# A change to a kernel

A Trainium2 kernel in raw Bass. Each change is traced through the code before it is run; then its result is given, and at the end why.

## The inputs

From the reference program:

~~~python
D_MODEL = 1024
BATCH = 1
SEQ = 256
DEPTH = 1
MEM_LEN = 256
HEAD_DIM = 64
LRU_WIDTH = D_MODEL // 2
LRU_BLOCKS = 8
LRU_BLOCK_W = LRU_WIDTH // LRU_BLOCKS
CONV_W = 4
LRU_C = 8.0
MOBA_HEADS = 4
MOBA_WIDTH = MOBA_HEADS * HEAD_DIM
MOBA_BLOCK = 256
MOBA_TOPK = 3
Q_CHUNK = 128
MEM_HEADS = 4
MEM_WIDTH = MEM_HEADS * HEAD_DIM
MIX_WIDTH = LRU_WIDTH + MOBA_WIDTH + MEM_WIDTH
IN_WIDTH = 2 * LRU_WIDTH + 3 * MOBA_WIDTH + MEM_WIDTH
D_FF = ((8 * D_MODEL // 3 + 127) // 128) * 128
NORM_EPS = 1e-6
DEPTH_2 = 2
CHUNK = 64
Q_BLOCK = 128
EPS = 1e-6
MAX_OFFSET = 4096
HG_HEADS = 4
HG_DK = 128
HG_DV = 128
HG_WIDTH = HG_HEADS * HG_DV
MLA_HEADS = 8
MLA_NOPE = 64
MLA_ROPE = 32
MLA_V = 64
MLA_Q_LORA = 384
MLA_KV_LORA = 256
MLA_DQK = MLA_NOPE + MLA_ROPE
MLA_WIDTH = MLA_HEADS * MLA_V
ROPE_BASE = 10000.0
N_EXPERTS = 16
N_GROUPS = 4
EXPERTS_PER_GROUP = N_EXPERTS // N_GROUPS
TOPK_GROUPS = 1
TOP_K = 2
D_EXPERT = 512
IN_COLS = int(sum(IN_SIZES))
_drawn_inputs = setup_inputs
def setup_inputs(seed=0):
    out = dict(first_inputs(seed))
    for name, value in second_inputs(seed + 1).items():
        if name != "x":
            out[name + "_2"] = value
    return out
def setup_inputs(seed=0):
    import zlib
    import numpy as np
    out = dict(_drawn_inputs(seed))
    spreads = {}
    factors = {'ffn1_norm': 3.167,
     'mix_norm': 4.784,
     'mem_norm': 8.0,
     'lru_a_b': 27.211,
     'lru_x_b': 21.348,
     'moba_q_norm': 6.528,
     'moba_k_norm': 4.124,
     'mem_q_norm': 5.165,
     'mem_k_norm': 8.0,
     'ffn2_norm': 3.191,
     'norm1_g_2': 4.068,
     'hg_lb_logits_2': 4.631,
     'hg_norm_g_2': 29.069,
     'q_norm_g_2': 21.704,
     'kv_norm_g_2': 19.268,
     'final_g_2': 8.724,
     'lru_conv_b': 3.359,
     'norm2_g_2': 8.0,
     'router_bias_2': 8.0}
    for name, (base, spread) in spreads.items():
        noise = np.random.default_rng([zlib.crc32(name.encode()), seed]).standard_normal(out[name].shape)
        drawn = base * np.exp(spread * noise) if base else spread * noise
        out[name] = __import__('jax').numpy.asarray(drawn.astype(out[name].dtype))
    for name, factor in factors.items():
        out[name] = (out[name] * factor).astype(out[name].dtype)
    return out
~~~

## The kernel

This version passes the check below. Parts that the changes do not touch are left out, as marked.

~~~python
from contextlib import ExitStack
import numpy as np
import concourse.bass as bass
from concourse import mybir
F32 = mybir.dt.float32
F32R = mybir.dt.float32r
I32 = mybir.dt.int32
U8 = mybir.dt.uint8
ALU = mybir.AluOpType
ACT = mybir.ActivationFunctionType
AX = mybir.AxisListType
P = 128
SEQ = 256
T = SEQ // P
D = 1024
KC = D // P
# ... lines 17 to 19 left out
LC = LW // P
LRU_C = 8.0
DFF = 2816
LAYERS = 2
HGH, DK = 4, 128
QL, KVL, ROPE, NOPE, MV = 384, 256, 32, 64, 64
MH = 8
DQK = NOPE + ROPE
NE, NG, EPG, DE = 16, 4, 4, 512
CHUNK = 64
FB = 256
RING = 6
TILE = 2048
# ... lines 33 to 43 left out
HALF, QUART = P // 2, P // 4
WIDE = (3, 6, 9, 12)
NARROW = tuple(p for p in range(1, NE) if p not in WIDE)
QUARTER = (2, 5, 8, 11, 14, 15)
# ... lines 48 to 53 stand in the diff
    off = {"gate": 0, "up": 1}[kind]
    return off if c == 0 else 3 * c - 1 + off
def build(nc, a):
    ctx = ExitStack()
    with ctx:
        def sb(name, shape, dt=F32):
            return ctx.enter_context(nc.sbuf_tensor("sb_" + name, shape, dt))
        def sem(name):
            return ctx.enter_context(nc.semaphore(name))
        bank = [ctx.enter_context(nc.psum_tensor(f"bank{i}", [P, 512], F32)) for i in range(8)]
# ... lines 64 to 69 stand in the diff
        small_a = sb("small_a", [P, 2, 512])
        small_b_at = nc.sbuf_base
# ... lines 72 to 84 left out
        lbc = sb("lbc", [P, 8, HGH])
# ... lines 86 to 92 left out
        ranks = sb("ranks", [P, 3, NE])
        rank = ranks[:, 0, :]
        router = sb("router", [P, KC, 32])
        rbias = sb("rbias", [P, NE])
        fits = sb("fits", [P, 8], I32)
        by_slot = sb("by_slot", [P, 8])
        w_slot = by_slot[:, 0:1]
# ... lines 100 to 104 left out
        def view(at, *shape):
            n = int(np.prod(shape))
            assert at + n <= ARENA, (at, shape)
            v = arena[:, at:at + n]
            if len(shape) == 2:
                v = v.rearrange("p (a b) -> p a b", b=shape[1])
            if len(shape) == 3:
                v = v.rearrange("p (a b c) -> p a b c", b=shape[1], c=shape[2])
            if len(shape) == 4:
                v = v.rearrange("p (a b c d) -> p a b c d", b=shape[1], c=shape[2], d=shape[3])
            return v
        def rounded(name, at, *shape):
            assert at + int(np.prod(shape)) <= ARENA
            return nc.alloc_sbuf_tensor_at("sb_" + name, [P, *shape], F32R, offset=arena_at + 4 * at)
        def over(name, at, *shape):
            return nc.alloc_sbuf_tensor_at("sb_" + name, [P, *shape], F32R, offset=at)
        w_hi = rounded("w_hi", 10240, 2, TILE)
        w_lo = over("w_lo", ring_at, RING, TILE)
        hT_hi = over("hT_hi", hT_at, KC, SEQ)
# ... lines 124 to 147 left out
        xl = view(19456, LC, SEQ + 4)
# ... lines 149 to 151 left out
        lt = view(2048, LC, SEQ)
        lt2 = view(3072, LC, SEQ)
        gel = view(5120, LC, SEQ)
# ... lines 155 to 207 left out
        key = view(7424, NE)
# ... lines 209 to 216 left out
        moe_hi = rounded("moe_hi", 10240, 3, TILE)
# ... lines 218 to 224 left out
        posT = rounded("posT", 18432, SEQ)
        pos_bc = view(18688, NE, SEQ)
        pick = rounded("pick", 22784, T, PICKS)
        rt = dist[:, :, :].rearrange("p t (a b) -> p (t a) b", b=T * NE)
        slot_no = view(24064, T * NE)
        before = view(24096, P)
        slot_row = view(24224, PICKS)
        pick_own = view(24224, T, P)
        off_f = view(24880, 2, NE)
# ... lines 234 to 240 stand in the diff
            return P if e in WIDE else QUART if e in QUARTER else HALF
# ... lines 242 to 248 left out
        rows, row_loads = {}, []
        def param(tile, name, ap, n):
            at = sum(v[2] for v in rows.values() if v[0] == tile)
# ... lines 252 to 278 left out
        def col(name, i=0, n=1):
            tile, at, _ = rows[name]
            return pcol[:, tile, at + i:at + i + n]
        stream, place, total = [], {}, 0
# ... lines 283 to 314 left out
        for l in range(LAYERS):
# ... lines 316 to 336 left out
            expert_tiles(f"moe.{l}", in_rows(a["w_gate_2"][l]), in_rows(a["w_up_2"][l]), by_expert(a["w_down_2"][l]))
        class Signals(dict):
            def __missing__(self, name):
# ... lines 340 to 362 stand in the diff
                return FIRST.index(kind)
            if e == 1 and kind in FIRST[0:4]:
                return 6 + FIRST.index(kind)
            if kind in ("d0", "d1"):
                return 6 * NE - 2 + ("d0", "d1").index(kind) if e == NE - 1 else 10 + 6 * (e - 1) + ORDER.index(kind)
            return 10 + 6 * (e - 2) + ORDER.index(kind)
        def wide_tile(kind, e):
            return 6 * WIDE.index(e) + FIRST.index(kind)
        def ring_tile(buf, pos, kind):
            w = buf[:, pos % buf.shape[1], :]
            return w.rearrange("p (k n) -> p k n", n=kind)
# ... lines 374 to 390 left out
        def _(sp):
            sp.dma_start(x[:, :, :], a["x"][0].rearrange("(t p) d -> p t d", p=P)).then_inc(s["x_in"], 16)
            sp.wait_ge(s["zeroed"], 1)
# ... lines 394 to 404 stand in the diff
                    sp.dma_start(prow[heads_row + r:heads_row + r + 1, 1, half * HD:(half + 1) * HD],
                                 a[name]).then_inc(s["rows_in_hw"], 16)
            for l in range(LAYERS):
                sp.dma_start(abrow[0:48, l, :], a["ada_b_2"][l].rearrange("(r c) -> r c", c=P)).then_inc(s["rows_in_hw"], 16)
            for entry in stream:
# ... lines 410 to 413 left out
                if len(entry) == 4:
                    _, gate, up, down = entry
# ... lines 416 to 419 left out
                    load(pos + 1, half(gate, 0, 0))
                    load(pos + 2, half(gate, 0, 1))
# ... lines 422 to 428 stand in the diff
                        load(pos + tile_of("g0", p), half(gate, e, 0), i, STEP)
                        load(pos + tile_of("g1", p), half(gate, e, 1), i, STEP)
                        load(pos + tile_of("u1", p), half(up, e, 1), i, STEP)
                    def down_up(p, e, e_before, i=0):
                        load(pos + tile_of("u0", p), half(up, e, 0), i, STEP)
# ... lines 434 to 442 stand in the diff
                        third = expert_at(3, i)
# ... lines 444 to 453 left out
                _, n, gate, up, down = entry
                layer = ("ffn1", "ffn2").index(entry[0])
                ada_w = a["ada_w_2"][layer].rearrange("(k p) n -> p k n", p=P)
                def ada_load(g, j, i=0):
# ... lines 458 to 466 left out
                    dst = ada_in[:, j % 2, 0:src.shape[1] * src.shape[2]].rearrange("p (k n) -> p k n", n=src.shape[2])
                    sp.dma_start(dst, src).then_inc(ada_full[j % 2], 16)
                def step(i, c, first=False):
# ... lines 470 to 494 left out
        def _(pool):
            done = [0]
            def link(ins):
                done[0] += 1
                ins.then_inc(s["pool_chain"], 1)
                pool.wait_ge(s["pool_chain"], done[0])
# ... lines 501 to 538 left out
            for column, n in ((half_col, HALF), (quarter_col, QUART)):
                for g in range(P // n):
# ... lines 541 to 551 stand in the diff
            upper = []
# ... lines 553 to 566 left out
            for l in range(LAYERS):
                pool.wait_ge(s["x"], 16 + 8 * l)
                pool.iota(slot_row, [[1, PICKS]], base=1, channel_multiplier=0, allow_small_or_imprecise_dtypes=True)
# ... lines 570 to 575 stand in the diff
                pool.wait_ge(s["xn_hi"], l + 1)
                by_row = xn[:, :, :].rearrange("p t (h q k) -> p (t h) k q", h=2, k=4)
                hi, lo = [z[:, :, :].rearrange("p t (h k q) -> p (t h) k q", h=2, k=4) for z in xn_parts]
                pool.tensor_tensor(lo, by_row, hi.bitcast(F32), ALU.subtract).then_inc(s["xn_lo"], 1)
            pool.dma_start(fin, a["final_g_2"].partition_broadcast(P)).then_inc(s["small_loads"], 16)
        @block.scalar
        def _(act):
# ... lines 583 to 597 left out
            def rows(t):
                norms[0] += 1
                act.wait_ge(s["inv"], norms[0])
                c = slice(512, D)
                A(xn[:, t, c], x[:, t, c], ACT.Copy, scale=stat[:, 4, t:t + 1]).then_inc(s["xn_act"], 1)
# ... lines 603 to 619 left out
            def turn(run, dst, scale, bias):
# ... lines 621 to 626 left out
            def every_token(l):
                pos0 = place[f"moe.{l}"]
                def step(e, i=0):
# ... lines 630 to 642 left out
            def turn_parts(run, scale, ks=range(KC)):
                for k in ks:
# ... lines 645 to 647 left out
                    if k % 2:
                        ins.then_inc(s["hT_hi"], 1)
            def turn_parts_biased(run, scale, bias):
                for k in range(KC):
# ... lines 652 to 655 left out
                    if k % 2:
# ... lines 657 to 663 stand in the diff
                    A(mix_hi(name)[:, c], ring[:, pos % RING, c], ACT.Copy).then_inc(s["mix_hi"], 1)
            def ffn_begin(name, halves=(0, 1)):
                pos = place[name]
                act.wait_ge(ring_full[pos % RING], 16 * (pos // RING + 1))
                for half in halves:
                    c = slice(half * TILE // 2, (half + 1) * TILE // 2)
                    A(w_hi[:, 0, c], ring[:, pos % RING, c], ACT.Copy).then_inc(s["w_hi"], 1)
            def ffn(name, n, base, between=None):
                pos0 = place[name]
# ... lines 673 to 681 left out
                    act.wait_ge(tiles_used, RING * i + (pos0 + ffn_pos(n, "gate", c) + 1))
# ... lines 683 to 688 left out
                def step(i, c):
# ... lines 690 to 707 left out
            def sparse(l):
                pos0 = place[f"moe.{l}"]
                def consumed(kind, e, i=0):
# ... lines 711 to 724 stand in the diff
                      bias=modp[:, 0, k:k + 1]).then_inc(s["xg_act"], 1)
                def window(e, i=0):
                    off = act.value_load(order_i[0:1, 1, bass.ds(TURN * i + e, 1)], min_val=0, max_val=T * SEQ)
                    act.wait_ge(s["w_psum"], TURN * i + (NE * l + e))
                    if e in WIDE:
                        A(pick_own, pick[:, :, bass.ds(off, P)].bitcast(F32), ACT.Copy).then_inc(s["pick_own"], 1)
                        A(xw_parts[0][:, :, :], xg[:, :, bass.ds(off, P)], ACT.Copy)
                        A(xw_wide, xg[:, :, bass.ds(off, P)], ACT.Copy).then_inc(s["wide_in"], 1)
# ... lines 733 to 854 left out
# ... lines 855 to 873 stand in the diff
# ... lines 874 to 880 left out
# ... lines 881 to 888 stand in the diff
            A(v2[:, 0], two[2], ACT.Copy).then_inc(s["v_out"], 1)
# ... lines 890 to 892 left out
            for r in range(8):
# ... lines 894 to 914 stand in the diff
# ... lines 915 to 920 left out
            A(mixT[:, 6:8, :], PV_BANK[1][:, :].rearrange("p (a c) -> p a c", a=2), ACT.Copy).then_inc(s["mix_heads"], 1)
# ... lines 922 to 928 stand in the diff
# ... lines 929 to 931 left out
            for l in range(LAYERS):
# ... lines 933 to 994 left out
                for n, L in enumerate(LEVELS):
# ... lines 996 to 1001 left out
                    dst = hf[:, :, :].rearrange("p h s -> p (h s)").rearrange("p (m two c) -> p m two c", two=2, c=L)
# ... lines 1003 to 1071 left out
        @block.tensor
# ... lines 1073 to 1079 stand in the diff
            def turn(ks=range(KC), by_row=False):
# ... lines 1081 to 1085 left out
                for t, k in order:
                    pe.wait_ge(s["xn"], T * (turns[0] - 1) + t + 1 + (turns[0] > 1))
# ... lines 1088 to 1165 left out
            def rows_product(pos, lhs, out, start, stop, i=0, by_quarter=False):
# ... lines 1167 to 1175 left out
                ins.then_inc(tiles_used, 1)
            def every_token(l):
                pos0 = place[f"moe.{l}"]
                def rows(kind, e, out, kh, i=0):
                    at = pos0 + tile_of(kind, e)
                    landed(at, i)
                    w = slot_view(at, 512)
# ... lines 1183 to 1193 stand in the diff
                def gate_up(e, i=0):
                    rows("g0", e, bank[4:6], 0, i)
                    rows("g1", e, bank[4:6], 1, i)
                    rows("u1", e, bank[6:8], 1, i)
                rows("u0", 0, bank[6:8], 0)
                gate_up(0)
# ... lines 1200 to 1210 stand in the diff
                h_parts = (hT_hi, hT_lo)
                hid_parts = (hid_hi, hid_lo)
                def parts(i, q, kind):
                    pe.wait_ge(s["w_lo"], RING * i + (3 * base + q + 1))
                    return ring_tile(w_hi, q, kind), ring_tile(w_lo, pos0 + q, kind)
                def first(i, c, early=False):
# ... lines 1217 to 1259 left out
            def sparse(l):
                pos0 = place[f"moe.{l}"]
                W6 = 6 * len(WIDE)
                def gather():
                    pe.wait_ge(s["routed"], 3 * l + 1)
                    pe.wait_ge(s["xn_hi"], l + 1)
                    pe.wait_ge(s["xn_lo"], l + 1)
# ... lines 1267 to 1270 left out
                        ins.then_inc(s["gathered"], 1)
# ... lines 1272 to 1282 stand in the diff
                            pe.wait_ge(s["narrow_in"], 2 * i + (len(NARROW) * l + NARROW.index(e) + 1))
                        else:
                            pe.wait_ge(s["xg_act"], (KC // 2) * l + 2 * kh + 2)
                            pe.wait_ge(s["xg_dve"], (KC // 2) * l + 2 * kh + 2)
                        w = whole(kind, e, 512, i)
                        m, xw = slots_of(e), input_of(e)
                        for k in range(4):
                            for c in range(P // m):
                                ins = mm(out[c * m:(c + 1) * m, 0:4 * m], xw[:, 4 * kh + k, :],
                                         w[:, k, c * 4 * m:(c + 1) * 4 * m], start=kh == 0 and k == 0, stop=kh == 1 and k == 3)
                        ins.then_inc(tiles_used, 1)
                        return
                    pe.wait_ge(s["wide_lo"], i + (len(WIDE) * l + WIDE.index(e) + 1))
                    w = parts(kind, e, 512, i)
                    for k in range(4):
                        for m, (xp, wp) in enumerate(PARTS):
                            ins = mm(out[:, :], xw_parts[xp][:, 4 * kh + k, 0:P], w[wp][:, k, :],
                                     start=kh == 0 and k == 0 and m == 0, stop=kh == 1 and k == 3 and m == 2)
                    ins.then_inc(tiles_used, 1)
# ... lines 1302 to 1316 left out
                def down(e, i=0):
                    pe.wait_ge(s["m_hid_hi"], TURN * i + (NE * l + e + 1))
                    if e not in WIDE:
                        if e in QUARTER:
                            for kh, kind in enumerate(("d0", "d1")):
                                w = whole(kind, e, 1024, i)
                                for kk in range(2):
                                    for c in range(4):
                                        ins = mm(bank[6][c * QUART:(c + 1) * QUART, 0:SEQ],
                                                 hidT_quarter[:, (2 * kh + kk) * QUART:(2 * kh + kk + 1) * QUART],
                                                 w[:, kk, c * SEQ:(c + 1) * SEQ], start=kh == 0 and kk == 0, stop=kh == 1 and kk == 1)
                                ins.then_inc(tiles_used, 1)
                            return
                        h = hidT_half.rearrange("p (j s) -> p j s", j=2)
                        for kh, kind in enumerate(("d0", "d1")):
                            w = whole(kind, e, 1024, i)
                            for kk in range(2):
                                for c in range(2):
                                    ins = mm(bank[6][c * HALF:(c + 1) * HALF, :], h[:, kk, kh * HALF:(kh + 1) * HALF],
                                             w[:, kk, c * 512:(c + 1) * 512], start=kh == 0 and kk == 0, stop=kh == 1 and kk == 1)
                            ins.then_inc(tiles_used, 1)
                        return
                    pe.wait_ge(s["m_hid_lo"], i + (len(WIDE) * l + WIDE.index(e) + 1))
                    h = [z.rearrange("p (k s) -> p k s", k=4) for z in (hidT_hi, hidT_lo)]
                    for kh, kind in enumerate(("d0", "d1")):
                        w = parts(kind, e, 1024, i)
                        for kk in range(2):
                            for m, (hp, wp) in enumerate(PARTS):
                                for half in range(2):
                                    ins = mm(bank[6 + half][:, :], h[hp][:, 2 * kh + kk, :], w[wp][:, kk, half * 512:(half + 1) * 512],
                                             start=kh == 0 and kk == 0 and m == 0, stop=kh == 1 and kk == 1 and m == 2)
                        ins.then_inc(tiles_used, 1)
# ... lines 1349 to 1391 left out
                def gate_up(e, i=0):
                    pe.wait_ge(s["w_slot"], TURN * i + (NE * l + e + 1))
                    rows("g0", e, bank[4], 0, i)
                    rows("g1", e, bank[4], 1, i)
                    rows("u1", e, bank[5], 1, i)
                def expert(e, i=0):
                    rows("u0", e, bank[5], 0, i)
                    weights(e, i)
                    down(e - 1, i)
                    gate_up(e, i)
                    scatter(e - 1, i)
                    turn_hidden(e, i)
# ... lines 1404 to 1496 left out
            def scores(att):
                for t in range(T):
# ... lines 1499 to 1503 left out
                                     qkT[par * HD:(par + 1) * HD, 2 * att + 1, pair, 0:keys], start=True, stop=True)
# ... lines 1505 to 1516 stand in the diff
                             xb[:, c, :], start=True, stop=True)
# ... lines 1518 to 1532 stand in the diff
            pe.wait_ge(s["att_bank"], 2)
            for h in range(4):
                for t in range(T):
                    for kb in range(T):
                        ins = tr(PT_BANK[1][h][:, kb * SEQ + t * P:kb * SEQ + (t + 1) * P],
# ... lines 1538 to 1544 stand in the diff
            ins.then_inc(s["att_pT"], 1)
# ... lines 1546 to 1787 left out
        def _(v):
            done = [0]
            def link(ins):
                done[0] += 1
                ins.then_inc(s["dve_chain"], 1)
                v.wait_ge(s["dve_chain"], done[0])
# ... lines 1794 to 1904 left out
            def ffn(name, n, base, between=(), behind=KC):
                pos0 = place[name]
                def split(i, q):
                    for half in range(2):
                        v.wait_ge(s["w_hi"], 2 * RING * i + (2 * (3 * base + q) + half + 1))
                        c = slice(half * TILE // 2, (half + 1) * TILE // 2)
                        slot = (pos0 + q) % RING
# ... lines 1912 to 1916 left out
                    v.wait_ge(tiles_used, RING * i + (pos0 + ffn_pos(n, "up", c) + 1))
# ... lines 1918 to 1940 left out
                def step(i, c, meanwhile=lambda n: None):
# ... lines 1942 to 1969 left out
# ... lines 1970 to 1980 stand in the diff
                    ts(xg[:, k, 0:2 * SEQ], IN_BANK[k][:, :], modp[:, 1, k:k + 1], modp[:, 0, k:k + 1], M, AD)\
                        .then_inc(s["xg_dve"], 1)
                def wide_input(e, i=0):
                    v.wait_ge(s["wide_in"], i + (len(WIDE) * l + WIDE.index(e) + 1))
                    tt(xw_parts[1][:, :, :], xw_wide, xw_parts[0][:, :, :].bitcast(F32), ALU.subtract).then_inc(s["wide_lo"], 1)
                def weights(e, i=0):
                    v.wait_ge(s["w_psum"], TURN * i + (NE * l + e + 1))
                    cp(w_slot, bank[4][:, 0:1]).then_inc(s["w_slot"], 1)
# ... lines 1989 to 2173 left out
            def taps(j):
# ... lines 2175 to 2182 left out
                else:
# ... lines 2184 to 2190 stand in the diff
            link(tt(lruc[:, 4, :], lruc[:, 3, :], lruc[:, 3, :], M))
# ... lines 2192 to 2196 left out
            link(stt(lruc[:, 5, :], lruc[:, 6, :], 2.0, lruc[:, 7, :], M, AD))
# ... lines 2198 to 2204 stand in the diff
            link(sum_squares(2, 2))
            inverse_root(16, HD, lambda: taps(2), first=16)
# ... lines 2207 to 2223 left out
            for t in range(T):
                v.wait_ge(s["att_s"], t + 1)
                for par in range(2):
                    for pair in range(2):
                        r = 8 + 2 * (2 * pair + par) + t
                        ins = v.tensor_reduce(stat[:, 7, r:r + 1], S_BANK[1][2 * t + par][:, pair * SEQ:(pair + 1) * SEQ], AX.X, ALU.max)
            link(ins)
# ... lines 2231 to 2237 stand in the diff
            ins.then_inc(s["att_p"], 1)
            by_t = att_p[0].rearrange("p (h t) c -> p h t c", t=T)
            neg_top, sums, top, inv_sum = [stat[:, n, 0:8].rearrange("p (h t) -> p h t", t=T) for n in (4, 5, 7, 6)]
            for t in range(T):
# ... lines 2242 to 2248 left out
                v.wait_ge(s["att_bank"], t + 1)
# ... lines 2250 to 2256 stand in the diff
                    ins = ts(by_t[:, h, t, 0:keys], by_t[:, h, t, 0:keys], inv_sum[:, h, t:t + 1], None, M)
            ins.then_inc(s["att_p"], 1)
            v.wait_ge(s["att_pT"], 1)
# ... lines 2260 to 2273 stand in the diff
            link(tt(li[:, :, :], li[:, :, :], lt[:, :, :], M))
            link(v.tensor_tensor_scan(lt_flat, a_flat,
                                      li[:, :, :].rearrange("p c s -> p (c s)"), 0.0, M, AD))
            tt(mixT[:, 0:4, :], lt[:, :, :], gel[:, :, :], M).then_inc(s["mix_step_dve"], 1)
# ... lines 2278 to 2287 left out
            for l in range(LAYERS):
# ... lines 2289 to 2558 left out
                tt(r(15), r(13), mx.unsqueeze(2).broadcast_to([P, T, NE]), M).then_inc(s["combine"], 1)
                v.wait_ge(s["counts"], run)
# ... lines 2561 to 2577 stand in the diff
                link(v.tensor_reduce(own2[:, 1, :], rows3(own), AX.X, AD))
                link(tt(own2[:, 2, :], own2[:, 1, :], own2[:, 0, :], ALU.subtract))
# ... lines 2580 to 2590 left out
                ts(turned_order, ranks[:, 2, :], own_rank, None, ALU.is_equal).then_inc(s["routed"], 1)
                def order_row(src):
                    v.wait_ge(s["pos_turned"], 3 * l + 1)
                    cp(order_i[0:1, :, :].rearrange("p a e -> p (a e)"), src[0:1, 0:2 * NE]).then_inc(s["order"], 1)
                v.wait_ge(s["fits"], run)
                fits_ = v.value_load(fits[0:1, 0:1], min_val=0, max_val=1)
# ... lines 2597 to 2602 stand in the diff
                    cp(combT[:, :], bank[2][0:NE, 0:SEQ]).then_inc(s[f"full_dve.{l}"], 1)
                    v.wait_ge(s[f"full_pe.{l}"], 2)
                    for n in range(4, 8):
# ... lines 2606 to 2612 stand in the diff
                        for name, n in SLOT_COUNTS["v"]:
# ... lines 2614 to 2616 left out
            v.wait_ge(s["xn"], 17)
# ... lines 2618 to 2638 left out
~~~

## The check

Each version is built for the chip and then run in the instruction-level simulator with its race detector on. The run must end, and the outputs must be finite and agree with the reference within bounds. A version can fail by a data race, a semaphore race, a deadlock, NaN or inf, wrong values, a read of memory that it has not written, or a refusal by the build. The simulator fills memory that was never written with NaN and refuses most reads of bytes that still belong to an earlier tile.

## Change 1, to the kernel above

~~~diff
--- before.py
+++ after.py
@@ -48,6 +48,8 @@
 N_HALF = len(NARROW) - len(QUARTER)
 TURN = 3
 STEP = 6 * TURN
+SLOTS = 9
+ROUNDS = STEP // SLOTS
 def ffn_pos(n, kind, c):
     if kind == "down":
         return 3 * n - 1 if c == n - 1 else 3 * c + 4
@@ -64,6 +66,7 @@
         x = sb("x", [P, T, D])
         hT_at = nc.sbuf_base
         hT = sb("hT", [P, KC, SEQ])
+        xn_at = nc.sbuf_base
         xn = sb("xn", [P, T, D])
         ring_at = nc.sbuf_base
         ring = sb("ring", [P, RING, TILE])
@@ -234,7 +237,10 @@
         own = view(24912, T * NE)
         own2 = view(24944, 3, T)
         fin = level_mask[:, :, :].rearrange("p a b -> p (a b)")
-        sel_r = over("sel_r", hT_at, NE, P)
+        sel_r = rounded("sel_r", 10240, NE, P)
+        hT_copy = view(16384, KC, SEQ)
+        more_slots = (view(8192, TILE), xn[:, :, :].rearrange("p t d -> p (t d)"), hT[:, :, :].rearrange("p k s -> p (k s)"))
+        more_lo = (rounded("lo_6", 8192, TILE)[:, :], over("lo_7", xn_at, TILE)[:, :], hT_hi[:, :, :].rearrange("p k s -> p (k s)"))
         hid, hidT_hi, hidT_lo = small_a[:, 1, :], hid_hi[:, 0, :], hid_hi[:, 1, :]
         hidT_half, hidT_quarter = small_b[:, 0, 0:SEQ], small_b[:, 0, 0:P]
         def slots_of(e):
@@ -340,23 +346,52 @@
                 self[name] = sem(name)
                 return self[name]
         s = Signals()
-        ring_full = [sem(f"ring_full{i}") for i in range(RING)]
+        ring_full = [sem(f"ring_full{i}") for i in range(SLOTS)]
         tiles_used = sem("tiles_used")
         ada_full = [sem(f"ada_full{n}") for n in range(2)]
         block = ctx.enter_context(nc.Block())
+        def in_moe(pos):
+            for l in range(LAYERS):
+                if 0 <= pos - place[f"moe.{l}"] < 6 * NE:
+                    return l, pos - place[f"moe.{l}"]
+            return None
+        def slot_of(pos):
+            moe = in_moe(pos)
+            if not moe:
+                return pos % RING
+            k = moe[1] % SLOTS
+            return (place[f"moe.{moe[0]}"] + k) % RING if k < RING else k
+        def loads_of_slot(pos):
+            moe = in_moe(pos)
+            rounds = -(-6 * NE // SLOTS)
+            if not moe:
+                past = sum(pos >= place[f"moe.{l}"] for l in range(LAYERS))
+                return pos // RING + 1 - past * (NE - rounds)
+            l, rel = moe
+            k, turn = rel % SLOTS, rel // SLOTS
+            if k < RING:
+                return (place[f"moe.{l}"] + k) // RING + 1 - l * (NE - rounds) + turn
+            return l * (rounds - 1) + turn + 1
+        def slot_at(pos):
+            k = slot_of(pos)
+            return ring[:, k, :] if k < RING else more_slots[k - RING]
+        def lo_at(pos):
+            k = slot_of(pos)
+            return w_lo[:, k, :] if k < RING else more_lo[k - RING]
         def slot_view(pos, kind):
-            w = ring[:, pos % RING, :]
+            w = slot_at(pos)
             if kind == 3 * QL:
                 return w[:, 0:3 * QL].rearrange("p (k n) -> p k n", k=3)
             if kind in (512, 1024):
                 return w.rearrange("p (k n) -> p k n", n=kind)
             return w[:, 0:KC * kind].rearrange("p (k n) -> p k n", k=KC)
+        MIX_ACT = dict(small_exp=1, xl=2, mem_qk=3, lru_ri=4, moba_qk=5, mem_exp=6, lru_a=7, moba_exp=8, gel=10, lru_mult=11)
         MIX_STEP = dict(mem_qkn=1, lru_xb=2, mem_qk=3, moba_qkn=4, moba_qk=5, mem_pT_out=6, lru_m2=7, mix_lru=8)
         SLOT_COUNTS = dict(
             act=(("xg_act", KC // 2), ("moe_hi", 12 * len(WIDE)), ("pick_own", NE - 1),
                  ("wide_in", len(WIDE)), ("narrow_in", len(NARROW)), ("m_silu", NE), ("m_hid_hi", NE), ("ye_hi", NE), ("pos_out", NE // 2)),
             pe=(("gathered", KC), ("pos_turned", 2), ("pos_bc", NE // 2), ("w_psum", NE), ("m_hidT", NE), ("scattered", NE), ("put_round", len(QUARTER))),
-            v=(("xg_dve", KC // 2), ("moe_lo", 6 * len(WIDE)), ("wide_lo", len(WIDE)), ("posT", 4), ("w_slot", NE),
+            v=(("xg_dve", KC // 2), ("moe_lo", 6 * len(WIDE)), ("wide_lo", len(WIDE)), ("w_slot", NE),
                ("m_prod", NE), ("m_hid_lo", len(WIDE)), ("put", NE), ("ye_lo", len(WIDE))))
         def tile_of(kind, e):
             if e == 0:
@@ -394,11 +429,15 @@
             for tile_, at, n, ap in row_loads[1::3]:
                 sp.dma_start(prow[at:at + n, tile_, :], ap).then_inc(s["rows_in_hw"], 16)
             def load(pos, src, i=0, step=RING):
-                if not (isinstance(i, int) and pos < RING):
+                moe = in_moe(pos)
+                if moe and moe[1] >= RING:
+                    if moe[1] >= SLOTS:
+                        sp.wait_ge(tiles_used, step * i + (pos - SLOTS + 1))
+                elif not (isinstance(i, int) and pos < RING):
                     sp.wait_ge(tiles_used, step * i + (pos - RING + 1))
                 n, k = src.shape[2], src.shape[1]
-                dst = ring[:, pos % RING, 0:n * k].rearrange("p (k n) -> p k n", k=k)
-                sp.dma_start(dst, src).then_inc(ring_full[pos % RING], 16)
+                dst = slot_at(pos)[:, 0:n * k].rearrange("p (k n) -> p k n", k=k)
+                sp.dma_start(dst, src).then_inc(ring_full[slot_of(pos)], 16)
             load(0, stream[0][2](0, 0))
             for r, name in enumerate(HEAD_GAINS[2:], 2):
                 for half in range(2):
@@ -422,7 +461,13 @@
                     load(pos + 3, half(up, 0, 1))
                     load(pos + 4, down_half(0, 0))
                     load(pos + 5, down_half(0, 1))
+                    load(pos + 6, half(up, 1, 0))
+                    sp.wait_ge(s["logit_groups"], l + 1)
+                    sp.wait_ge(s["xn_lo"], l + 1)
+                    load(pos + 7, half(gate, 1, 0))
                     sp.wait_ge(s["order"], l + 1)
+                    load(pos + 8, half(gate, 1, 1))
+                    load(pos + 9, half(up, 1, 1))
                     def expert_at(p, i=0):
                         return sp.value_load(order_i[0:1, 0, bass.ds(TURN * i + p, 1)], min_val=0, max_val=NE - 1)
                     def gate_up(p, e, i=0):
@@ -434,9 +479,6 @@
                         load(pos + tile_of("d0", p - 1), down_half(e_before, 0), i, STEP)
                         load(pos + tile_of("d1", p - 1), down_half(e_before, 1), i, STEP)
                         gate_up(p, e, i)
-                    e1 = expert_at(1)
-                    load(pos + 6, half(up, e1, 0))
-                    gate_up(1, e1)
                     with sp.Fori(0, (NE - 4) // TURN) as i:
                         before_, wide = expert_at(1, i), expert_at(2, i)
                         down_up(2, wide, before_, i)
@@ -541,11 +583,11 @@
                     link(pool.iota(column[g * n:(g + 1) * n, :], [[0, 1]], base=0, channel_multiplier=1,
                                    allow_small_or_imprecise_dtypes=True))
             n_wide = len(WIDE)
-            pool.memset(ranks[:, 2, 1:2], float(n_wide))
-            for p, first in ((2, n_wide + N_HALF), (3, 0), (4, n_wide + 1)):
+            pool.memset(ranks[:, 2, 1:2], float(NE - 2))
+            for p, first in ((2, n_wide + N_HALF - 1), (3, 0), (4, n_wide)):
                 ins = pool.iota(ranks[:, 2, p::TURN], [[1, len(range(p, NE, TURN))]], base=first, **row)
             link(ins)
-            pool.memset(ranks[:, 2, NE - 1:NE], float(NE - 2))
+            pool.memset(ranks[:, 2, NE - 1:NE], float(NE - 3))
             pool.memset(level_mask[:, 0:7, :], 0.0)
             link(pool.memset(chunk_seg[:, :], 1.0))
             pool.memset(chunk_seg[:, :].rearrange("p (m c) -> p m c", c=CHUNK)[:, :, 0:1], 0.0)
@@ -570,6 +612,7 @@
                 pool.iota(slot_col[:, 0:1], [[0, 1]], base=0, channel_multiplier=1, allow_small_or_imprecise_dtypes=True)
                 pool.memset(xg[:, :, 2 * SEQ:PICKS], 0.0)
                 pool.memset(key[:, 0:1], -1.0)
+                pool.memset(key[:, 1:2], -0.5)
                 link(pool.memset(before, 1.0))
                 pool.affine_select(out=before, in_=before, compare_op=ALU.is_ge, fill=0.0, base=-1,
                                    pattern=[[1, P]], channel_multiplier=-1).then_inc(s["slot_patterns"], 1)
@@ -657,7 +700,7 @@
                         ins.then_inc(s["hT_hi"], 1)
             def split(name, after=None, halves=(0, 1)):
                 pos, j = place[name], split_no[name]
-                act.wait_ge(ring_full[pos % RING], 16 * (pos // RING + 1))
+                act.wait_ge(ring_full[slot_of(pos)], 16 * loads_of_slot(pos))
                 used(after or split_tiles[j - 2])
                 for half in halves:
                     c = slice(half * TILE // 2, (half + 1) * TILE // 2)
@@ -711,14 +754,14 @@
                     act.wait_ge(tiles_used, STEP * i + (pos0 + tile_of(kind, e) + 1))
                 def hi(kind, e, i=0):
                     at, j = pos0 + tile_of(kind, e), wide_tile(kind, e)
-                    act.wait_ge(ring_full[at % RING], 16 * TURN * i + 16 * (at // RING + 1))
+                    act.wait_ge(ring_full[slot_of(at)], 16 * ROUNDS * i + 16 * loads_of_slot(at))
                     if j % 6 >= 3:
                         consumed(FIRST[j % 6 - 3], e, i)
                     else:
                         act.wait_ge(tiles_used, STEP * i + (pos0 + tile_of(FIRST[j % 6 + 3], e) + 1 - STEP))
                     for half in range(2):
                         c = slice(half * TILE // 2, (half + 1) * TILE // 2)
-                        A(moe_hi[:, j % 3, c], ring[:, at % RING, c], ACT.Copy).then_inc(s["moe_hi"], 1)
+                        A(moe_hi[:, j % 3, c], slot_at(at)[:, c], ACT.Copy).then_inc(s["moe_hi"], 1)
                 def expert_input(k):
                     act.wait_ge(s["gathered"], KC * l + k + 1)
                     A(xg[:, k, 0:2 * SEQ], IN_BANK[k][:, :], ACT.Identity, scale=modp[:, 1, k:k + 1],
@@ -855,19 +898,19 @@
             def qk_out(w, run):
                 act.wait_ge(s["qkT"], run)
                 A(qkT[:, w], QK_BANK[w][:, :].rearrange("p (a c) -> p a c", a=2), ACT.Identity, scale=col("heads", w))\
-                    .then_inc(s["qk_act"], 1)
+                    .then_inc(s["mix_step_act"], 1)
             square_piece(3, "mem_kv0")
             used("mem_kv1")
             A(v2[:, 1], two[2], ACT.Copy).then_inc(s["v_out"], 1)
             act.wait_ge(s["small_in"], 2)
             A(lruc[:, 2, :], lruc[:, 1, :], ACT.Exp, scale=-1.0)
             A(lbc[:, 2, :], lbc[:, 0, :], ACT.Exp)
-            A(lbc[:, 3, :], lbc[:, 1, :], ACT.Exp).then_inc(s["small_exp"], 1)
+            A(lbc[:, 3, :], lbc[:, 1, :], ACT.Exp).then_inc(s["mix_step_act"], 1)
             act.wait_ge(s["zeroed"], 4)
             for n, name in enumerate(("w_in7", "w_in4")):
                 split(name)
                 ins = A(xl[:, 2 * n:2 * n + 2, 3:3 + SEQ], two[3 + n], ACT.Copy)
-            ins.then_inc(s["xl"], 1)
+            ins.then_inc(s["mix_step_act"], 1)
             split("w_in5")
             square_piece(2, "w_in7")
             root(next(roots))
@@ -881,8 +924,8 @@
             for g, gate, bias in ((0, lr, "ab"), (1, li, "xb")):
                 for c in range(LC):
                     ins = A(gate[:, c, :], LRU_BANK[2 * g + c // 2][:, (c % 2) * SEQ:(c % 2 + 1) * SEQ], ACT.Sigmoid, bias=col(bias, c))
-            ins.then_inc(s["lru_ri"], 1)
-            act.wait_ge(s["lru_ri"], 1)
+            ins.then_inc(s["mix_step_act"], 1)
+            act.wait_ge(s["mix_step_act"], MIX_ACT["lru_ri"])
             for c in range(LC):
                 A(lt[:, c, :], lr[:, c, :], ACT.Tanh, scale=lruc[:, 9, c:c + 1])
             used("w_in6")
@@ -894,21 +937,21 @@
                 h, t = r // 2, r % 2
                 ins = A(att_p[1][:, r, :], S_BANK[1][2 * t + h % 2][:, (h // 2) * SEQ:(h // 2 + 1) * SEQ], ACT.Exp,
                         bias=stat[:, 4, 8 + r:9 + r], scale=HD ** -0.5, accum_out=stat[:, 5, 8 + r:9 + r])
-            ins.then_inc(s["att_exp"], 1)
+            ins.then_inc(s["mix_step_act"], 1)
             for c in range(LC):
                 ins = A(lt2[:, c, :], lr[:, c, :], ACT.Exp, scale=lruc[:, 8, c:c + 1])
-            ins.then_inc(s["lru_a"], 1)
+            ins.then_inc(s["mix_step_act"], 1)
             for t in range(T):
                 act.wait_ge(s["att_max"], 2 + t)
                 keys = SEQ if t else P
                 for r in range(t, 8, T):
                     ins = A(att_p[0][:, r, 0:keys], att_p[0][:, r, 0:keys], ACT.Exp, bias=stat[:, 4, r:r + 1], scale=HD ** -0.5,
                             accum_out=stat[:, 5, r:r + 1])
-                ins.then_inc(s["att_exp"], 1)
+                ins.then_inc(s["mix_step_act"], 1)
             used("w_in3")
             for n, gate_bank in enumerate((two[2], two[5])):
                 ins = A(gel[:, 2 * n:2 * n + 2, :], gate_bank, ACT.Gelu_apprx_tanh)
-            ins.then_inc(s["xl"], 1)
+            ins.then_inc(s["mix_step_act"], 1)
             act.wait_ge(s["att_pT"], 1)
             for h in range(2):
                 ins = A(mem_pT[:, h].rearrange("p a b -> p (a b)"), PT_BANK[1][h][:, :], ACT.Copy)
@@ -922,7 +965,7 @@
             act.wait_ge(s["att_pv"], 2)
             A(mixT[:, 4:6, :], PV_BANK[0][:, :].rearrange("p (a c) -> p a c", a=2), ACT.Copy).then_inc(s["mix_heads"], 1)
             act.wait_ge(s["mix_step_dve"], MIX_STEP["lru_m2"])
-            A(lt[:, :, :], lt[:, :, :], ACT.Sqrt).then_inc(s["lru_mult"], 1)
+            A(lt[:, :, :], lt[:, :, :], ACT.Sqrt).then_inc(s["mix_step_act"], 1)
             act.wait_ge(s["ada_turned"], 1)
             A(ada_rows, bank[0][:, :], ACT.Copy).then_inc(s["ada_rows"], 1)
             ffn_begin("ffn2")
@@ -1073,7 +1116,7 @@
         def _(pe):
             mm, tr = pe.matmul, pe.transpose
             def landed(pos, i=0):
-                pe.wait_ge(ring_full[pos % RING], 16 * i + 16 * (pos // RING + 1))
+                pe.wait_ge(ring_full[slot_of(pos)], 16 * ROUNDS * i + 16 * loads_of_slot(pos))
             PARTS = ((0, 0), (0, 1), (1, 0))
             QUARTERS = ((0, 0), (0, 1), (1, 0), (1, 1))
             turns = [0]
@@ -1183,11 +1226,11 @@
                     for j in range(4):
                         for k in range(4):
                             ins = mm(out[j // 2][:, (j % 2) * SEQ:(j % 2 + 1) * SEQ], w[:, k, j * P:(j + 1) * P],
-                                     hT[:, 4 * kh + k, :], start=kh == 0 and k == 0 and j % 2 == 0,
+                                     hT_copy[:, 4 * kh + k, :], start=kh == 0 and k == 0 and j % 2 == 0,
                                      stop=kh == 1 and k == 3, skip_group_check=True)
                     ins.then_inc(tiles_used, 1)
                 def down(e, i=0, first=False, last=False):
-                    pe.wait_ge(s[f"full_dve.{l}"], 2 * i + (2 * e + 4))
+                    pe.wait_ge(s[f"full_dve.{l}"], 2 * TURN * i + (2 * e + 4))
                     h = small_b[:, :, :].rearrange("p a (b s) -> p (a b) s", b=2)
                     for kh, kind in enumerate(("d0", "d1")):
                         rows_product(pos0 + tile_of(kind, e), h[:, 2 * kh:2 * kh + 2, :], acc, first and kh == 0, last and kh == 1, i)
@@ -1200,11 +1243,16 @@
                 down(0, first=True)
                 rows("u0", 1, bank[6:8], 0)
                 gate_up(1)
-                with pe.Fori(0, NE - 2) as i:
-                    pe.wait_ge(s[f"full_dve.{l}"], 2 * i + 6)
-                    rows("u0", 2, bank[6:8], 0, i)
-                    down(1, i)
-                    gate_up(2, i)
+                def expert(e, i=0):
+                    pe.wait_ge(s[f"full_dve.{l}"], 2 * TURN * i + (2 * e + 2))
+                    rows("u0", e, bank[6:8], 0, i)
+                    down(e - 1, i)
+                    gate_up(e, i)
+                with pe.Fori(0, (NE - 4) // TURN) as i:
+                    for e in (2, 3, 4):
+                        expert(e, i)
+                expert(NE - 2)
+                expert(NE - 1)
                 down(NE - 1, last=True)
             def ffn(name, n, base, turned):
                 pos0 = place[name]
@@ -1272,11 +1320,10 @@
                 def parts(kind, e, n, i):
                     j = wide_tile(kind, e)
                     pe.wait_ge(s["moe_lo"], 6 * i + (W6 * l + j + 1))
-                    return ring_tile(moe_hi, j, n), ring_tile(w_lo, pos0 + tile_of(kind, e), n)
+                    return ring_tile(moe_hi, j, n), ring_tile(lo_at(pos0 + tile_of(kind, e)).unsqueeze(1), 0, n)
                 def whole(kind, e, n, i):
-                    at = pos0 + tile_of(kind, e)
-                    pe.wait_ge(ring_full[at % RING], 16 * TURN * i + 16 * (at // RING + 1))
-                    return ring_tile(ring, at, n)
+                    landed(pos0 + tile_of(kind, e), i)
+                    return slot_view(pos0 + tile_of(kind, e), n)
                 def rows(kind, e, out, kh, i=0):
                     if e not in WIDE:
                         if e:
@@ -1505,12 +1552,12 @@
                     ins.then_inc(s["att_s"], 1)
             pe.wait_ge(s["mix_step_dve"], MIX_STEP["mem_qkn"])
             turn_heads((2, 3))
-            pe.wait_ge(s["xl"], 1)
+            pe.wait_ge(s["mix_step_act"], MIX_ACT["xl"])
             pe.wait_ge(s["small_loads"], SMALL_IN)
             pe.wait_ge(s["mix_step_dve"], MIX_STEP["lru_xb"])
             for g in range(2):
                 if g:
-                    pe.wait_ge(s["qk_act"], 1)
+                    pe.wait_ge(s["mix_step_act"], MIX_ACT["mem_qk"])
                     pe.wait_ge(s["mix_step_dve"], MIX_STEP["mem_qk"])
                 for c in range(LC):
                     ins = mm(LRU_BANK[2 * g + c // 2][:, (c % 2) * SEQ:(c % 2 + 1) * SEQ], lru_w_all[:, g, c, :],
@@ -1518,15 +1565,15 @@
             ins.then_inc(s["lru_gates"], 1)
             pe.wait_ge(s["v_out"], 1)
             by_token("w_in6", bank[2], hT_lo)
-            pe.wait_ge(s["lru_ri"], 1)
+            pe.wait_ge(s["mix_step_act"], MIX_ACT["lru_ri"])
             scores(1)
             pe.wait_ge(s["mix_step_dve"], MIX_STEP["moba_qkn"])
             turn_heads((0, 1))
             pe.wait_ge(s["v_out"], 2)
             by_feature("w_in2", bank[2], hT_lo)
-            pe.wait_ge(s["qk_act"], 2)
+            pe.wait_ge(s["mix_step_act"], MIX_ACT["moba_qk"])
             pe.wait_ge(s["mix_step_dve"], MIX_STEP["moba_qk"])
-            pe.wait_ge(s["att_exp"], 1)
+            pe.wait_ge(s["mix_step_act"], MIX_ACT["mem_exp"])
             scores(0)
             by_feature("w_in3", bank[5], hT_lo)
             pe.wait_ge(s["att_p"], 1)
@@ -1538,7 +1585,7 @@
                                  att_p[1][:, 2 * h + t, kb * P:(kb + 1) * P], ident[:, :])
             ins.then_inc(s["att_pT"], 1)
             pe.wait_ge(s["att_p"], 2)
-            pe.wait_ge(s["xl"], 2)
+            pe.wait_ge(s["mix_step_act"], MIX_ACT["gel"])
             for c in range(12):
                 h, (t, kb) = c // 3, ((0, 0), (1, 0), (1, 1))[c % 3]
                 ins = tr(PT_BANK[0][c // 4][:, (c % 4) * P:(c % 4 + 1) * P], att_p[0][:, 2 * h + t, kb * P:(kb + 1) * P], ident[:, :])
@@ -1970,11 +2017,11 @@
             def sparse(l):
                 pos0 = place[f"moe.{l}"]
                 def lo(kind, e, i=0):
-                    slot, j = (pos0 + tile_of(kind, e)) % RING, wide_tile(kind, e)
+                    at, j = pos0 + tile_of(kind, e), wide_tile(kind, e)
                     for half in range(2):
                         v.wait_ge(s["moe_hi"], 12 * i + (12 * len(WIDE) * l + 2 * j + half + 1))
                         c = slice(half * TILE // 2, (half + 1) * TILE // 2)
-                        ins = tt(w_lo[:, slot, c], ring[:, slot, c], moe_hi[:, j % 3, c].bitcast(F32), ALU.subtract)
+                        ins = tt(lo_at(at)[:, c], slot_at(at)[:, c], moe_hi[:, j % 3, c].bitcast(F32), ALU.subtract)
                     ins.then_inc(s["moe_lo"], 1)
                 def expert_input(k):
                     v.wait_ge(s["gathered"], KC * l + k + 1)
@@ -2184,7 +2231,7 @@
                     ins.then_inc(s["mix_step_dve"], 1)
             sum_squares(3, 1)
             split("w_in7")
-            v.wait_ge(s["small_exp"], 1)
+            v.wait_ge(s["mix_step_act"], MIX_ACT["small_exp"])
             link(ts(lruc[:, 3, :], lruc[:, 2, :], 2.0, None, AD))
             link(v.reciprocal(lruc[:, 3, :], lruc[:, 3, :]))
             link(tt(lruc[:, 3, :], lruc[:, 2, :], lruc[:, 3, :], M))
@@ -2198,7 +2245,7 @@
             ts(lruc[:, 8, :], lruc[:, 5, :], -LRU_C, None, M)
             link(ts(lruc[:, 9, :], lruc[:, 5, :], LRU_C, None, M))
             split("w_in4")
-            v.wait_ge(s["xl"], 1)
+            v.wait_ge(s["mix_step_act"], MIX_ACT["xl"])
             taps(0)
             taps(1)
             split("w_in5")
@@ -2231,7 +2278,7 @@
             ts(stat[:, 4, 8:16], stat[:, 7, 8:16], -HD ** -0.5, None, M).then_inc(s["att_max"], 1)
             qk_out(1, 2)
             split("w_in3")
-            v.wait_ge(s["att_exp"], 1)
+            v.wait_ge(s["mix_step_act"], MIX_ACT["mem_exp"])
             link(v.reciprocal(stat[:, 6, 8:16], stat[:, 5, 8:16]))
             for r in range(8):
                 ins = ts(att_p[1][:, r, :], att_p[1][:, r, :], stat[:, 6, 8 + r:9 + r], None, M)
@@ -2250,7 +2297,7 @@
                 link(v.tensor_reduce(top[:, :, t:t + 1], by_t[:, :, t, 0:keys], AX.X, ALU.max))
                 ts(neg_top[:, :, t], top[:, :, t], -HD ** -0.5, None, M).then_inc(s["att_max"], 1)
             for t in range(T):
-                v.wait_ge(s["att_exp"], 2 + t)
+                v.wait_ge(s["mix_step_act"], MIX_ACT["moba_exp"] + t)
                 keys = SEQ if t else P
                 link(v.reciprocal(inv_sum[:, :, t], sums[:, :, t]))
                 for h in range(4):
@@ -2260,14 +2307,14 @@
             for h in range(2, 4):
                 ins = cp(mem_pT[:, h].rearrange("p a b -> p (a b)"), PT_BANK[1][h][:, :])
             ins.then_inc(s["mix_step_dve"], 1)
-            v.wait_ge(s["lru_a"], 1)
+            v.wait_ge(s["mix_step_act"], MIX_ACT["lru_a"])
             sc = small_a[:, :, :].rearrange("p a b -> p (a b)")
             lt_flat = lt[:, :, :].rearrange("p c s -> p (c s)")
             a_flat = lt2[:, :, :].rearrange("p c s -> p (c s)")
             link(tt(sc, a_flat, a_flat, M))
             link(stt(sc, sc, 1.0, lt_flat, AD, M))
             ts(lt_flat, sc, 1.0e-30, None, ALU.max).then_inc(s["mix_step_dve"], 1)
-            v.wait_ge(s["lru_mult"], 1)
+            v.wait_ge(s["mix_step_act"], MIX_ACT["lru_mult"])
             v.memset(lt[:, :, 0:1], 1.0)
             v.memset(lt2[:, :, 0:1], 0.0)
             link(tt(li[:, :, :], li[:, :, :], xb[:, :, :], M))
@@ -2561,17 +2608,18 @@
                 rows3 = lambda z: z.rearrange("p (t e) -> p t e", t=T)
                 count = bank[1][:, 2 * NE:3 * NE]
                 most = rt[:, 5, 0:8]
-                v.max(most, count[:, 1:NE])
+                v.tensor_reduce(rt[:, 5, 12:13], count[:, 0:2], AX.X, ALU.max)
+                v.max(most, count[:, 2:NE])
                 link(v.tensor_tensor_scan(off_f[:, 0, :], ones[:, 0:NE], count, 0.0, M, AD))
-                tt(rt[:, 5, 8:9], most[:, len(WIDE):len(WIDE) + 1], count[:, 0:1], ALU.max)
-                ts(rt[:, 5, 16:16 + NE - 1], count[:, 1:NE], float(QUART), None, ALU.is_gt)
+                tt(rt[:, 5, 8:9], most[:, len(WIDE):len(WIDE) + 1], rt[:, 5, 12:13], ALU.max)
+                ts(rt[:, 5, 16:16 + NE - 2], count[:, 2:NE], float(QUART), None, ALU.is_gt)
                 link(tt(off_f[:, 1, :], off_f[:, 0, :], count, ALU.subtract))
-                v.tensor_reduce(rt[:, 5, 10:11], rt[:, 5, 16:16 + NE - 1], AX.X, AD)
+                v.tensor_reduce(rt[:, 5, 10:11], rt[:, 5, 16:16 + NE - 2], AX.X, AD)
                 ts(rt[:, 5, 9:10], most[:, 0:1], float(P), None, ALU.is_le)
                 link(stt(rows3(own), rows3(bank[1][:, 0:2 * NE]), 1.0, off_f[:, 1:2, :].broadcast_to([P, T, NE]), AD, AD))
-                link(stt(rt[:, 5, 11:12], rt[:, 5, 10:11], float(len(WIDE) + N_HALF), rt[:, 5, 9:10], ALU.is_le, M))
-                stt(fits[:, 0:1], rt[:, 5, 8:9], float(HALF), rt[:, 5, 11:12], ALU.is_le, M).then_inc(s["fits"], 1)
-                stt(key[:, 1:NE], count[:, 1:NE], float(NE), rank[:, 1:NE], M, AD)
+                link(stt(rt[:, 5, 11:12], rt[:, 5, 10:11], float(len(WIDE) + N_HALF - 1), rt[:, 5, 9:10], ALU.is_le, M))
+                stt(fits[:, 0:1], rt[:, 5, 8:9], float(0), rt[:, 5, 11:12], ALU.is_le, M).then_inc(s["fits"], 1)
+                stt(key[:, 2:NE], count[:, 2:NE], float(NE), rank[:, 2:NE], M, AD)
                 tt(own, own, rt[:, 14, :], M)
                 link(stt(slot_no, bank[1][:, 0:2 * NE], 1.0, rt[:, 14, :], AD, M))
                 v.tensor_reduce(own2[:, 0, :], rows3(own), AX.X, ALU.max)
@@ -2597,6 +2645,10 @@
                 with v.If(fits_):
                     sparse(l)
                 with v.Else():
+                    v.wait_ge(s["xn_lo"], run)
+                    v.wait_ge(s["pos_turned"], 3 * l + 1)
+                    cp(hT_copy, hT[:, :, :]).then_inc(s["posT"], 4)
+                    v.wait_ge(s["posT"], 4 * run)
                     order_row(bank[3])
                     cp(sel[0:NE, :, :], turned_order[0:NE, :].unsqueeze(2).broadcast_to([NE, NE, P]))
                     v.wait_ge(s[f"full_pe.{l}"], 1)
@@ -2606,7 +2658,6 @@
                         ins = cp(cb[:, 2 * n:2 * n + 2, :].rearrange("p a b -> p (a b)"), bank[n][:, :])
                     ins.then_inc(s[f"full_dve.{l}"], 1)
                     v.wait_ge(s[f"full_dve.{l}"], 2)
-                    v.wait_ge(s["xn_lo"], run)
                     v.wait_ge(s[f"full_act.{l}"], 1)
                     every_token(l)
                     if l < LAYERS - 1:
~~~

### Trace

1. Hunks in order.
 - Constants: SLOTS=9, ROUNDS=18//9=2.
 - `xn_at` is recorded. `sel_r` moves from hT to arena 10240. `hT_copy` is arena 16384..18432. Extra weight slots: arena 8192..10240, xn, hT, with matching low parts.
 - Nine `ring_full` semaphores, and `slot_of`, `loads_of_slot`, `slot_at`, `lo_at`. `MIX_ACT` added. posT leaves SLOT_COUNTS["v"].
 - SP: `load` waits; expert 1 is preloaded statically at pos+6..pos+9.
 - Pool: `ranks` row 2 and `key[:,1:2]`.
 - Activation: split and hi waits; several semaphores merge into `mix_step_act`.
 - PE: `landed`, `hT_copy` as operand, a three-expert loop, `parts` and `whole`, renamed waits.
 - Vector: `lo`, renamed waits, routing counts, the `fits` threshold, and a copy of hT in the Else.

2. Which branch runs? `fits` becomes (rt[8] <= float(0)) times rt[11], where rt[8] = max(fifth largest of counts 2..15, max of counts 0..1). With 256 tokens and two picks there are 512 picks, so a zero here would need all of them in at most four experts. Practically fits=0, and `v.Else()` runs in both layers. The sparse code is built but not executed. Both branches are meant to give the same result, so the forced branch is not by itself a wrong value.

3. Routing operands. `v.max` over `count[:,2:NE]` has 14 elements, enough for eight outputs. rt row 5 cells: 0..7, 8, 9, 10, 11, 12, 16..29 out of 32, with no overlap. rt[12] and `most` are written before the linked scan and read after its wait. `count` (PSUM bank 1) is the sole PSUM tensor in each printed instruction.

4. Is the order still a permutation? Keys 0 and 1 are -1 and -0.5, the others are at least 0. Row 2 now gives p=1: 14; p=2,5,8,11,14: 8..12; p=3,6,9,12: 0..3; p=4,7,10,13: 4..7; p=15: 13. Position 0's constant is in a left-out line; 15 is the value missing. All ranks are distinct and position 1 always holds expert 1, which matches `load(pos + 6, half(up, 1, 0))` and the three static gate/up loads. `key[:,1:2]` is set by the pool beside `key[:,0:1]`, ahead of the `slot_patterns` increment, and the vector write is narrowed to `key[:, 2:NE]`, so nobody overwrites it.

5. Load counts. 96 tiles over 9 slots: k=0..5 get 11 loads, k=6..8 get 10. The old form gave 16 per ring slot, so later positions subtract 16-11=5 per past layer: `past * (NE - rounds)`. Within layer 1, k<6 uses base minus 5 plus turn; k>=6 uses 10+turn+1. Both agree. One layer is 96 = 16*6 positions, so ring phase is kept. After a moe, relative position 96 goes to the slot of k=0, whose last tile is 90; its wait is pos-5 = 91 tiles used. That closes it.

6. Does any old formula remain after a moe? `ffn_begin` keeps `pos // RING + 1`, but ffn1 and ffn2 belong to the first block, ahead of `moe.0`, where past=0. Split and `landed` were changed. Other waits on `ring_full`, if any, are in left-out lines.

7. SP loop. For rel>=9, `step * i + (pos - SLOTS + 1)` waits for tile rel-9, which had the same k. Each trip moves 18 tiles, exactly two rounds, hence 16*ROUNDS*i. First trip: rel 10 waits for 2 tiles; second trip: 20; last trip i=3: 56, as rel 64 needs tile 55 consumed. The tail for experts 14 and 15 covers rel 82..95 with i=0.

8. PE loop. (16-4)//3 = 4 trips cover e=2..13, then 14 and 15 explicitly. The old wait for e was 2(e-2)+6 = 2e+2; the new one is 6i+2e+2. `down(e-1)` waits 6i+2(e-1)+4, the same number. For e=4, i=3 (expert 13): 28; expert 15: 32; the final down: 34. No increment is skipped. Consumption u0, d0, d1, g0, g1, u1 follows the SP load order, so a look-ahead of 9 cannot cross itself.

9. Does the hT slot get overwritten under a reader? The Else does `cp(hT_copy, hT).then_inc(s["posT"], 4)`, waits `posT >= 4*run`, then runs `order_row`, which increments order. SP waits `order >= l+1` before pos+8 goes to hT. The Trainium skill's vector page warns that issue order and the DRAIN are not visibility; the explicit posT wait supplies completion. The copy's own input was consumed by the router products before `pos_turned >= 3l+1`.

10. Who reads hT_copy, and is it written by then? PE's rows use banks 4..7, and the vector engine copies those banks into cb after full_pe 2 and signals full_dve. The printed order puts the hT copy ahead of every full_dve increment. The PE lines that wait before `every_token` are left out, but bank reuse needs that wait. hT_copy and the weight slots are both F32, as hT was.

11. posT total: the sparse branch's four are matched by one increment of 4; the list entry is gone, so layer 1 reaches 8, not 12. An increment of 4 on a compute instruction: the Trainium skill's overview gives 1 as the compute step. How the builder emits the passing code's larger bulk counts is in left-out lines, so this stays a small doubt.

12. xn slot: pos+7 waits `logit_groups >= l+1` and `xn_lo >= l+1`. The pool's subtraction reading xn carries xn_lo, and it had waited for xn_hi. The PE transposes of xn precede the logits. Where logit_groups is incremented is left out. The next compute write of xn follows the last down.

13. Slot 6 has no wait of its own, but pos+5 waits for tiles_used >= pos, meaning every earlier tile is consumed. Arena 8192..10240 contents before that are in left-out lines. hT_copy at 16384 begins just after moe_hi (10240+6144) and ends where posT starts. `sel_r` takes 10240..12288, clear of hT_copy. The xn_lo wait now stands before both the copy and the sel write, so a pool write into arena parts is finished. Locations of cb, combT and sel are unprinted.

14. `mix_step_act`: printed increments are small_exp 1, xl 2, lru_ri 4, mem exp 6, lru_a 7, moba 8 and 9, gel 10, lru_mult 11. Numbers 3 and 5 belong to qk_out calls in left-out lines; PE requires the first before the g=1 gates, hence before lru_ri, and lines 890 to 892 leave room for the second. Only Activation increments it, in order, so no wait can be met by a different producer. Vector's `moba_exp + t` gives 8 and 9.

15. Build legality: `lo_at(...).unsqueeze(1)` gives [P,1,2048], and `ring_tile` takes index pos % 1 = 0. 8192+2048 and 16384+2048 lie inside the arena, whose views reach 24960. Functions using `place` are called only after the stream is filled.

16. Weighing: counts, slots and loops agree in every printed line. The riskiest new access is the DMA of tile 8 into hT while PE still needs those activations; `v.wait_ge(s["posT"], 4 * run)` before `order_row`, with SP's order wait, closes it. Remaining doubts are unprinted arena overlaps. The forecast is a pass through the fallback branch.

Verdict before the run: it passes the check (chance of passing: 71 in 100).

### Result

The version passed the check.

## Why change 1 passed

A near version failed with a data race:

~~~text
RaceCondition: Single-core race (core 0)
WRITE(sb_ring) without proper synchronization with prior op READ(sb_w_lo_50) which is PE instruction #407, but this WRITE is only synchronized with PE instructions through #404. The current op is SDMA packets on HWDGE queue of SP (qSPDynamicHW) engines 0,1,2,3,4,5,6,7,8,9,10,11,12,13,14,15 (#33 on engine 0).
Prior Instruction I-3355 :  PE Matmult out=[dt.float32@bank7_set:[[512, 128], [1, 256]]] in=[dt.float32r@sb_hT_hi_51_set:[[2048, 128], [1, 256]], dt.float32r@sb_w_lo_50_set+6144:[[12288, 128], [1, 128]]] start_tensor_calc=False stop_tensor_calc=False tile_size=(128, 128) tile_position=(0, 0) 
[cut]
~~~

From that version to this one:

~~~diff
--- before.py
+++ after.py
@@ -434,6 +434,6 @@
                     if moe[1] >= SLOTS:
                         sp.wait_ge(tiles_used, step * i + (pos - SLOTS + 1))
-                elif pos >= RING:
-                    sp.wait_ge(tiles_used, pos - RING + 1)
+                elif not (isinstance(i, int) and pos < RING):
+                    sp.wait_ge(tiles_used, step * i + (pos - RING + 1))
                 n, k = src.shape[2], src.shape[1]
                 dst = slot_at(pos)[:, 0:n * k].rearrange("p (k n) -> p k n", k=k)
~~~

The easiest break was in `load`, shared by the MoE tiles and the feed-forward tiles. Splitting it by `in_moe(pos)` left an `elif` for everything still on `pos % RING`. Feed-forward steps pass a loop register as `i`, so their wait must grow each trip: `sp.wait_ge(tiles_used, step * i + (pos - RING + 1))`. Where a load inside a loop has `pos < RING`, the register must also defeat that shortcut, hence `isinstance(i, int)`; here no looped load has a position that low.

The near version kept only `pos >= RING` and `pos - RING + 1`. From the second trip on, its threshold had already been met.

The message fits. An SP load writes `sb_ring` while PE #407 still reads `sb_w_lo_50_set+6144`; 6144 / 2048 is slot 3, and `w_lo` lies at `ring_at`. The operand `sb_hT_hi_51_set` and 256 output columns point to the feed-forward product. The write was ordered only through #404. Which `load` call issued it is likely one in the left-out step lines.

The first kernel was protected by the same condition. The rule, from the code: inside a loop, a reload's wait on a semaphore that only rises, like `tiles_used`, must count the trips already consumed. The DMA skill page agrees that a semaphore wait happens on the issuing sequencer before dispatch. The simulator's pass says nothing certain about the chip.

The trace in hindsight. Steps 5 to 8 carried the pass: slot counts, load counts and loop thresholds recount correctly. The trace never tested the `elif` in `load` for the feed-forward loops, which is where the near version raced; step 7 ran only the MoE branch.

Step 15's "whose views reach 24960" does not match the printed code: the furthest printed view is `own2`, 24944 + 3*2 = 24950.

Step 12 (`logit_groups`), step 13 (earlier contents of 8192..10240, places of `cb`, `combT`, `sel`) and step 14 (`qk_out` calls) rested on left-out lines. Step 9's claim about router products before `pos_turned` was a guess. The run settles step 11's increment of 4 for the builder and simulator only.

To carry over. When a shared load helper is split for a new buffer layout, check that the branch left for the old users still adds `step * i` to its reuse wait, and run a second trip of their loop, not only of the loop that was changed.
